# Two transformer blocks with mixed attention, pooling and feed-forward layers

A Trainium2 kernel in Tile, and a series of changes to it. Each change is traced through the code, then its result is given.

The kernel runs two transformer blocks over 1024 tokens, with each float32 operand of a projection split into a high and a low float32r part by ScalarE and a subtracting engine. `Weights` streams weight pieces in list order through two `raw` slots, which `mix_load` shares. In block 1, `pipeline` orders the stages of 48 attention units, and `weave` places projection steps, then output-projection steps, among them by cost. Attention results go through the DRAM tiles `mxd`, and `down` accumulates in PSUM and adds into the resident tile `x`. TensorE follows the written order, and the framework's tracking of tile accesses and slots orders the other engines and the DMAs.

## The inputs

The reference program's inputs, by name, type and shape:

~~~text
x: float32 [1, 1024, 1024]
mix_norm_g: float32 [1, 1024]
w_in: float32 [1, 1024, 3080]
b_forget: float32 [1, 8]
lambda_q1: float32 [1, 64]
lambda_k1: float32 [1, 64]
lambda_q2: float32 [1, 64]
lambda_k2: float32 [1, 64]
diff_norm_g: float32 [1, 128]
w_out: float32 [1, 1024, 1024]
ffn_norm_g: float32 [1, 1024]
w_gate: float32 [1, 1024, 2816]
w_up: float32 [1, 1024, 2816]
w_down: float32 [1, 2816, 1024]
final_norm_g: float32 [1024]
norm_mix_g_2: float32 [1, 1024]
w_in_2: float32 [1, 1024, 2048]
w_pool_2: float32 [1, 4, 128, 128]
pool_scale_2: float32 [1, 512]
rpb_2: float32 [1, 8, 15, 31]
w_out_2: float32 [1, 1024, 1024]
norm_mlp_g_2: float32 [1, 1024]
w_up_2: float32 [1, 1024, 4096]
w_down_2: float32 [1, 4096, 1024]
final_g_2: float32 [1024]
~~~

## The kernel

This version passes the check below. Parts that the changes do not touch are left out, as marked.

~~~python
from contextlib import ExitStack
import numpy as np
import concourse.bass as bass
import concourse.tile as tile
from concourse import mybir
from concourse.masks import make_identity
from concourse._compat import with_exitstack
F32 = mybir.dt.float32
F32R = mybir.dt.float32r
AF = mybir.ActivationFunctionType
ALU = mybir.AluOpType
PSUM = bass.MemoryType.PSUM
DRAM = bass.MemoryType.DRAM
P = 128
NT = 8
NK = 8
S = 1024
EPS = 1e-6
NEG = -1e30
LAM_INIT = 0.2
BIG = 3.0e38
LAG = 2
LEAD1 = 10.0
LEAD2 = 12.0
RES2 = 12.0
WAIT3 = 10.0
def f32(ap):
    return ap.bitcast(F32)
class Weights:
    def __init__(self, k, raw_pool, depth):
        self.k, self.raw_pool, self.depth = k, raw_pool, depth
        self.todo, self.loaded = [], []
        self.pool_low = False
    def add(self, aps):
        self.todo += aps
    def prefetch(self, depth=None):
        while self.todo and len(self.loaded) < (depth or self.depth):
            ap = self.todo.pop(0)
            n = ap.shape[-1]
            raw = self.raw_pool.tile([P, 2112], F32, tag="raw", name="raw")
            self.k.nc.sync.dma_start(raw[:, :n], ap)
            self.loaded.append((raw, n))
    def ring(self, *pools):
        self.slots = [p for p, n in pools for _ in range(n)]
    def get(self):
        self.prefetch(1)
        raw, n = self.loaded.pop(0)
        out, m = [], n // 2
        for k in range(2):
            pool = self.slots.pop(0)
            self.slots.append(pool)
            h = pool.tile([P, max(m, 1024)], F32R, tag="wh", name="wh")
            l = pool.tile([P, max(m, 1024)], F32R, tag="wl", name="wl")
            self.k.split(h[:, :m], l[:, :m], raw[:, k * m:(k + 1) * m], self.pool_low)
            out.append((h[:, :m], l[:, :m]))
        self.prefetch()
        return out
class Kern:
    def __init__(self, tc, ctx, a):
        self.tc, self.nc, self.a = tc, tc.nc, a
        nc = self.nc
        self.const = ctx.enter_context(tc.tile_pool(name="const", bufs=1))
        self.raw = ctx.enter_context(tc.tile_pool(name="rawp", bufs=2))
        self.sm = ctx.enter_context(tc.tile_pool(name="small", bufs=8))
        self.ps = ctx.enter_context(tc.tile_pool(name="ps", bufs=4, space=PSUM))
        self.dram = ctx.enter_context(tc.tile_pool(name="scr", bufs=1, space=DRAM))
        self.ident = self.const.tile([P, P], F32, name="ident")
        make_identity(nc, self.ident)
        self.mhalf = self.const.tile([P, 1], F32, name="mhalf")
        nc.vector.memset(self.mhalf, -0.5)
        self.w = Weights(self, self.raw, 2)
    def one(self):
        return self.ps.tile([P, 512], F32, tag="one", name="one", bufs=8)
    def stat(self, n=1):
        return self.sm.tile([P, n], F32, tag=f"st{n}", name="st")
    def split(self, h, l, src, pool=False):
        self.nc.scalar.activation(h, src, AF.Copy)
        (self.nc.gpsimd if pool else self.nc.vector).tensor_tensor(l, src, f32(h), ALU.subtract)
    def rstd(self, ss, width):
        v = self.stat()
        self.nc.vector.tensor_scalar(v, ss, 1.0 / width, EPS, ALU.mult, ALU.add)
        r = self.stat()
        self.nc.gpsimd.tensor_tensor(r, v, self.mhalf, ALU.pow)
        return r
    def rms(self, y, x, g, out=None, width=1024):
        ss = self.stat()
        self.nc.scalar.activation(y, x, AF.Square, accum_out=ss)
        r = self.rstd(ss, width)
        self.nc.vector.scalar_tensor_tensor(y if out is None else out, x, r, g, ALU.mult, ALU.mult)
    def gain(self, pool, i, name):
        g = pool.tile([P, 1024], F32, tag=name, name=name, bufs=1)
        self.nc.sync.dma_start(g, self.a["gains"][i:i + 1, :].partition_broadcast(P))
        return g
    def to_act(self, y, t):
        nc = self.nc
        actH, actL = self.act
        for b in range(2):
            ps = self.one()
            for j in range(4):
                k = 4 * b + j
                nc.tensor.transpose(ps[:, j * P:(j + 1) * P], y[:, k * P:(k + 1) * P], self.ident)
            v = ps.rearrange("p (k t) -> p k t", t=P)
            self.split(actH[:, 4 * b:4 * b + 4, t * P:(t + 1) * P],
                       actL[:, 4 * b:4 * b + 4, t * P:(t + 1) * P], v)
    def act_tiles(self, pool):
        aH = pool.tile([P, NK, S], F32R, name="actH")
        aL = pool.tile([P, NK, S], F32R, name="actL")
        self.act = (aH, aL)
        return aH, aL
    def proj_T(self, ps, w, cols, half, part=None):
        aH, aL = self.act
        n = 0
        for j in range(2):
            wH, wL = (y.rearrange("p (k c) -> p k c", k=4) for y in w[j])
            for w_, ac in ((wH, aH), (wH, aL), (wL, aH)):
                for k in range(4):
                    if part is None or n // 8 == part:
                        self.nc.tensor.matmul(ps, lhsT=w_[:, k, cols:cols + P],
                                              rhs=ac[:, 4 * j + k, half * 512:half * 512 + 512],
                                              start=(n == 0), stop=(n == 23))
                    n += 1
    def proj_tok(self, ps, w, t):
        aH, aL = self.act
        n = 0
        for j in range(2):
            wH, wL = (y.rearrange("p (k c) -> p k c", k=4) for y in w[j])
            for w_, ac in ((wH, aH), (wL, aH), (wH, aL)):
                for k in range(4):
                    self.nc.tensor.matmul(ps, lhsT=ac[:, 4 * j + k, t * P:(t + 1) * P], rhs=w_[:, k, :],
                                          start=(n == 0), stop=(n == 23))
                    n += 1
    def down(self, x, ops, t):
        nc = self.nc
        dst = [self.one(), self.one()]
        n, last = 0, 12 * len(ops) - 2
        for aH, aL, w in ops:
            for kk in range(2):
                wH, wL = w[kk]
                for a_, w_ in ((aH, wH), (aH, wL), (aL, wH)):
                    for h in range(2):
                        nc.tensor.matmul(dst[h], lhsT=a_[:, kk, t * P:(t + 1) * P],
                                         rhs=w_[:, h * 512:(h + 1) * 512],
                                         start=(n < 2), stop=(n >= last))
                        n += 1
        for h, p_ in enumerate(dst):
            xs = x[:, t, h * 512:(h + 1) * 512]
            nc.vector.tensor_tensor(xs, p_, xs, ALU.add)
    @staticmethod
    def weave(main, fill, reserve=0.0, lead=0.0):
        pt, ft = sum(m[1] for m in main) - lead, sum(c for _, c in fill) - reserve
        fill, pd, fd, nf = list(fill), -lead, 0.0, 0
        def one():
            nonlocal fd, nf
            g, c = fill.pop(0)
            g()
            fd += c
            nf += 1
        for f, c, *need in main:
            while need and nf < need[0]:
                one()
            f()
            pd += c
            while fill and fd / ft < pd / pt and fd < ft:
                one()
        while fill:
            one()
    def qk(self, qh, ql, khl, nk):
        out = []
        for c in range(0, nk, 512):
            w = min(512, nk - c)
            ps = self.one()[:, :w]
            self.nc.tensor.matmul(ps, lhsT=qh, rhs=khl[:, c:c + w], start=True, stop=False)
            self.nc.tensor.matmul(ps, lhsT=ql, rhs=khl[:, c:c + w], start=False, stop=True)
            out.append(ps)
        return out
# ... lines 176 to 189 left out
    def load_qk(self, pool, qd, kd, hd, bufs):
        nc = self.nc
        qh = pool.tile([P, S], F32R, tag="qh", name="qh", bufs=bufs)
        ql = pool.tile([P, S], F32R, tag="ql", name="ql", bufs=bufs)
        khl = pool.tile([P, S], F32R, tag="khl", name="khl", bufs=bufs)
        e = slice(hd * 64, (hd + 1) * 64)
        for j in range(2):
            h = slice(j * 64, (j + 1) * 64)
            nc.sync.dma_start(f32(khl)[h], kd[j, e])
            nc.sync.dma_start(f32(qh)[h], qd[0, e])
            nc.sync.dma_start(f32(ql)[h], qd[1, e])
        return qh, ql, khl
    def load_v(self, pool, vd, c0, n):
        nc = self.nc
        out = []
        kts = 1024 // n
        for j in range(NT // kts):
            v = pool.tile([P, 1024], F32R, tag="v", name="v", bufs=4)
            v = v.rearrange("p (t c) -> p t c", c=n)
            nc.sync.dma_start(f32(v), vd[:, j * kts:(j + 1) * kts, c0:c0 + n])
            out += [v[:, k, :] for k in range(kts)]
        return out
    def transposes(self, pool, pair, g):
        nc = self.nc
        out = []
        for m in range(g + 1):
# ... lines 216 to 223 left out
            ph = pool.tile([P, 512], F32R, tag="pth", name="pth", bufs=4)
            pl = pool.tile([P, 512], F32R, tag="ptl", name="ptl", bufs=4)
            self.split(ph[:, :n * P], pl[:, :n * P], ps[:, :n * P])
            out.append((ph, pl))
        return out
    def head_out(self, pool, dst, ps, odd, n, view=None):
        nc = self.nc
        lo, hi = (64, 0) if odd else (0, 64)
        tmp = pool.tile([P, n], F32, tag="htmp", name="htmp", bufs=1)
        nc.scalar.activation(tmp[lo:lo + 64, :], ps[hi:hi + 64, :n], AF.Copy)
        a, b = ps[lo:lo + 64, :n], tmp[lo:lo + 64, :]
        if view:
            a, b = view(a), view(b)
        nc.vector.tensor_tensor(dst, a, b, ALU.add)
    def evac_qk(self, pool, ps, scale):
        nc = self.nc
        h = pool.tile([P, 512], F32R, tag="sh", name="sh")
        l = pool.tile([P, 512], F32R, tag="sl", name="sl")
        nc.scalar.activation(h, ps, AF.Copy, scale=scale)
        nc.vector.scalar_tensor_tensor(l, ps, scale, f32(h), ALU.mult, ALU.subtract)
        return h, l
    def norm_load(self, pool, gi):
        nc = self.nc
        xt, ys = [None] * NT, [None] * NT
        def load(t):
            xt[t] = pool.tile([P, S], F32, tag="e", name="xt", bufs=6)
            nc.sync.dma_start(xt[t], self.a["x"][t * P:(t + 1) * P, :])
        load(0)
        g = pool.tile([P, S], F32, tag="bias", name="gmix")
# ... lines 253 to 256 left out
        def norm(t):
            if t + 3 < NT:
                load(t + 3)
            ys[t] = pool.tile([P, S], F32, tag="b", name="y")
            self.rms(ys[t], xt[t], g)
        return norm, lambda t: self.to_act(ys[t], t)
    def block1_mix(self, enter_x):
        nc, tc, a = self.nc, self.tc, self.a
        mxd = [self.dram.tile([P, S], F32, name=f"mx{i}") for i in range(8)]
        vd = [self.dram.tile([P, NT, 512], F32, name=f"vd{i}") for i in range(4)]
        qd = [self.dram.tile([2, P, S], F32, name=f"q{i}") for i in range(8)]
        kd = [self.dram.tile([2, P, S], F32, name=f"k{i}") for i in range(8)]
        cd = self.dram.tile([8, S], F32, name="cd")
        pieces = [a["wv0"], a["wv"][0], a["wqk"][0], a["wqk"][1]]
        pieces += [{"v": lambda i: a["wv"][i - 1], "f": lambda i: a["wqk"][i], "d": lambda i: a["wqk"][4 + i]}[k](i)
                   for k, i in self.FILL]
        self.w.add(pieces)
        at_ctx = tc.tile_pool(name="att", bufs=2)
        at = at_ctx.__enter__()
        cT = at.tile([P, NT, 8], F32, name="cT", bufs=1)
        lam = at.tile([P, 1], F32, name="lam", bufs=1)
        tri = at.tile([P, P], F32, name="tri", bufs=1)
        gd = at.tile([P, P], F32, name="gd", bufs=1)
        at2_ctx = tc.tile_pool(name="att2", bufs=2)
        with tc.tile_pool(name="act", bufs=1, side="right") as apool, \
                tc.tile_pool(name="w1", bufs=2, side="right") as wp, \
                tc.tile_pool(name="stage", bufs=2, side="right") as st:
            self.act_tiles(apool)
            with tc.tile_pool(name="w1b", bufs=2, side="right") as wpb:
                self.w.ring((wp, 2), (wpb, 2))
                self.w.depth, self.w.pool_low = 1, True
                norm, trans = self.norm_load(at, 0)
                for t in range(NT):
                    norm(t)
                    if t == 1:
                        w = self.w.get()
                self.w.depth = 2
                lf = at.tile([P, NT, 8], F32, name="lf", bufs=1)
                for t in range(NT + LAG):
                    if t < NT:
                        trans(t)
                    if t == 5:
                        w1 = self.w.get()
                        self.w.pool_low = False
                    if t >= LAG:
                        self.proj_v(st, w, vd, 0, t - LAG, lf)
# ... lines 303 to 305 left out
                self.lambda_(at, lam)
                for t in range(NT):
                    self.proj_v(st, w1, vd, 1, t, lf)
                    if t == 1:
                        finish = self.forget(at, lf, cT, cd)
                    if t == 3:
                        w = self.w.get()
                for n in range(2):
                    for f, _ in self.proj_qk(st, qd, kd, n, w):
                        f()
                    w = None
                    if n == 0:
                        w = self.w.get()
                        finish()
            at2 = at2_ctx.__enter__()
            self.w.ring((wp, 2))
            fill, done = [], {("f", 0): 0, ("f", 1): 0}
            for kind, i in self.FILL:
                if kind == "v":
                    fill += self.proj_v_all(st, vd, i)
                else:
                    fill += self.proj_qk(st, qd, kd, i if kind == "f" else 4 + i)
                done[kind, i] = len(fill)
            fox = lambda i: self.fox_pair(at, at2, i, qd[i], kd[i], vd, cd, cT, tri, mxd[i], done["f", i])
            diff = lambda h: self.diff_head(at, at2, h, qd[4 + h], kd[4 + h], vd, gd, lam, mxd[4 + h], done["d", h])
            units = fox(0) + fox(1) + diff(0) + fox(2) + diff(1) + fox(3) + diff(2) + diff(3)
            steps = self.pipeline(units)
            cut = next(n for n, m in enumerate(steps) if m[2:] and m[2] == len(fill))
            self.weave(steps[:cut], fill, 0.0, -LEAD1)
        x = enter_x()
        steps = [m[:2] for m in steps[cut:]]
        self.weave(steps, self.w_out_early(x, mxd, (0, 1, 2), self.ops), RES2, LEAD2)
        self.ops[3] = self.mix_load(mxd, 3)
        at2_ctx.__exit__(None, None, None)
        at_ctx.__exit__(None, None, None)
        return x, mxd
    FILL = (("v", 2), ("d", 0), ("f", 2), ("d", 1), ("f", 3), ("v", 3), ("d", 2), ("d", 3))
    def proj_v(self, st, w, vd, pc, t, lf=None):
        nc = self.nc
        width = 264 if pc == 0 else 256
        ps = self.one()
        self.proj_tok(ps[:, :width], w, t)
        vt = st.tile([P, 512], F32R, tag="sh", name="vt")
# ... lines 349 to 359 left out
    def proj_v_all(self, st, vd, pc):
        w = []
        def f(t):
            if t == 0:
                w.append(self.w.get())
            self.proj_v(st, w[0], vd, pc, t)
        return [(lambda t=t: f(t), 2.6) for t in range(NT)]
    def proj_qk(self, st, qd, kd, i, w=None):
        nc = self.nc
        state = {"w": w}
        def f(qi, half, part):
            if state["w"] is None:
                state["w"] = self.w.get()
            if part == 0:
                state["ps"] = self.one()
            ps = state["ps"]
            self.proj_T(ps, state["w"], qi * P, half, part)
            if part == 2:
                hl = self.evac_qk(st, ps, 0.125 if qi == 0 else 1.0)
                for x in range(2):
                    nc.sync.dma_start((qd, kd)[qi][i][x, :, half * 512:(half + 1) * 512], f32(hl[x]))
        return [(lambda q=q, h=h, p=p: f(q, h, p), 1.73) for q in range(2) for h in range(2) for p in range(3)]
    def lambda_(self, vp, lam):
        nc, a = self.nc, self.a
        lv_ = vp.tile([P, 256], F32, tag="htmp", name="lv", bufs=1)
        lv = lv_.rearrange("p (a b) -> p a b", a=4)
        nc.sync.dma_start(lv_, a["lams"][0:1, :].partition_broadcast(P))
        prod = vp.tile([P, 64], F32, tag="dt1", name="lprod", bufs=1)
        e = []
        for j in range(2):
            acc = self.stat()
            nc.vector.tensor_tensor_reduce(prod, lv[:, 2 * j, :], lv[:, 2 * j + 1, :], op0=ALU.mult, op1=ALU.add,
                                           scale=1.0, scalar=0.0, accum_out=acc)
            ex = self.stat()
            nc.scalar.activation(ex, acc, AF.Exp)
            e.append(ex)
        nc.vector.tensor_tensor(lam, e[0], e[1], ALU.subtract)
        nc.vector.tensor_scalar(lam, lam, LAM_INIT, None, ALU.add)
    def forget(self, at, lfT, cT, cd):
        nc, a = self.nc, self.a
        mk = lambda nm: at.tile([8, S], F32, tag="e", name=nm, bufs=6)
        lf = mk("lf")
        for t in range(0, NT, 4):
            pf = self.one()
            for k in range(4):
                nc.tensor.transpose(pf[:8, k * P:(k + 1) * P], lfT[:, t + k, :], self.ident)
            nc.vector.tensor_copy(lf[:, t * P:(t + 4) * P], pf[:8, :])
        b = at.tile([8, 1], F32, tag="bf", name="bf", bufs=1)
        nc.sync.dma_start(b, a["b_forget"])
        z, u, t1, t2, t3 = mk("z"), mk("u"), mk("t1"), mk("t2"), mk("t3")
        nc.vector.tensor_scalar(z, lf, b, None, ALU.add)
        nc.scalar.activation(u, z, AF.Abs)
        nc.scalar.activation(u, u, AF.Exp, scale=-1.0)
        nc.vector.tensor_scalar(t1, u, 1.0, None, ALU.add)
        nc.scalar.activation(t2, t1, AF.Ln)
        nc.vector.tensor_scalar(t1, t1, 1.0, None, ALU.subtract)
        nc.vector.tensor_tensor(t1, u, t1, ALU.subtract)
        nc.scalar.activation(t3, t2, AF.Exp, scale=-1.0)
        nc.vector.tensor_tensor(t1, t1, t3, ALU.mult)
        nc.vector.tensor_tensor(t2, t2, t1, ALU.add)
        nc.vector.tensor_scalar(z, z, 0.0, None, ALU.min)
        nc.vector.tensor_tensor(z, z, t2, ALU.subtract)
        nc.vector.memset(t3, 0.0)
        nc.vector.tensor_tensor_scan(u, z, t3, 0.0, ALU.add, ALU.add)
        nc.vector.tensor_scalar(t1, u, -1.0, None, ALU.mult)
        nc.sync.dma_start(cd, t1)
        def finish():
            ps = self.one()
            for t in range(NT):
                nc.tensor.transpose(ps[:, t * 8:t * 8 + 8], u[:, t * P:(t + 1) * P], self.ident[:8, :8])
            nc.vector.tensor_copy(cT.rearrange("p t h -> p (t h)"), ps[:, :64])
        return finish
    GROUPS = (3, 0, 2, 1)
    @staticmethod
    def pipeline(units):
        out = []
        n = len(units)
        get = lambda k, j: units[k][j] if 0 <= k < n and len(units[k]) > j else []
        for k in range(-2, n + 5):
            out += get(k + 2, 4)
            s1, s2, s3, s4 = get(k, 0), get(k - 2, 1), get(k - 3, 2), get(k - 4, 3)
            h = (len(s1) + 1) // 2
            out += s1[:h] + s2 + s3[:1] + s1[h:] + s4 + s3[1:]
        return out
    def fox_pair(self, at, at2, i, qd, kd, vd, cd, cT, tri, mxd, need):
# ... lines 445 to 447 left out
        def load(hd):
            h = 2 * i + hd
            nc_row = at.tile([P, S], F32, tag="bias", name="negc")
            nc.sync.dma_start(nc_row, cd[h:h + 1, :].partition_broadcast(P))
            st[hd] = self.load_qk(at2, qd, kd, hd, 3) + (self.load_v(at2, vd[i // 2], (h % 4) * P, P), nc_row)
        def scores(u, hd, g, q):
            if u["first"] and hd == 0 and q == 0:
                st["mix"] = at2.tile([P, S], F32, tag="mix", name="mix", bufs=1)
# ... lines 456 to 460 left out
            b = at.tile([P, S], F32, tag="b", name="b")
# ... lines 462 to 464 left out
            e = at.tile([P, S], F32, tag="e", name="e", bufs=6)
# ... lines 466 to 468 left out
        def values(u, hd, g):
            v = st[hd][3]
            o = self.one()
            for kt in range(2 * g + 2):
                full = kt < 2 * g + 1
                off = (kt % 2) * 256
                for x in range(2):
                    p_ = u["pts"][kt // 2][x]
                    last = kt == 2 * g + 1 and x == 1
                    nc.tensor.matmul(o[:, :256] if full else o[:, 128:256], lhsT=v[kt],
                                     rhs=p_[:, off:off + (256 if full else 128)],
                                     start=(kt == 0 and x == 0), stop=last)
            self.head_out(at, st["mix"][hd * 64:(hd + 1) * 64, g * 256:(g + 1) * 256], o, hd == 1, 256)
            if hd == 1 and g == self.GROUPS[-1]:
                nc.sync.dma_start(mxd, st["mix"])
        for hd in range(2):
            for g in self.GROUPS:
                u = {"e": [], "first": g == self.GROUPS[0]}
                def trans(u=u, g=g):
                    u["pts"] = self.transposes(at2, u["e"], g)
                qc = lambda q: 0.12 * (2 * g + q + 1)
                units.append(([(lambda u=u, hd=hd, g=g, q=q: scores(u, hd, g, q), qc(q)) for q in range(2)],
                              [(trans, 0.11 * (4 * g + 3))],
                              [(lambda u=u, hd=hd, g=g: values(u, hd, g), 0.22 * (2 * g + 2))],
                              [], [(lambda hd=hd: load(hd), 0.0, need)] if u["first"] else []))
        return units
    def diff_head(self, at, at2, h, qd, kd, vd, gd, lam, mxd, need):
# ... lines 496 to 498 left out
        def load():
            st["al"] = at.tile([P, S], F32, tag="bias", name="alibi")
            nc.sync.dma_start(st["al"], self.a["alibi"][:, h, :])
            st["qk"] = [self.load_qk(at2, qd, kd, c, 3) for c in range(2)]
            st["v"] = self.load_v(at2, vd[2 + h // 2], (h % 2) * 256, 256)
        def scores(u, g, q, c):
            if u["first"] and q == 0 and c == 0:
                st["mix"] = at2.tile([P, S], F32, tag="mix", name="mix", bufs=1)
# ... lines 507 to 511 left out
            if c == 0:
                e = at.tile([P, S], F32, tag="e", name="e", bufs=6)
            else:
                e = at.tile([P, S], F32, tag="b", name="e1")
            r = self.softmax_exp(ps, st["al"][:, S - nk:], e[:, :nk])
            if c == 0:
                u["e"].append(e)
                u["r"] = r
            else:
# ... lines 521 to 524 left out
        def values(u, g, q):
            qt = 2 * g + q
            o = self.one()
            for kt in range(qt + 1):
# ... lines 529 to 531 left out
                for x in range(2):
                    nc.tensor.matmul(o[:, :256], lhsT=u["pts"][kt // 2][x][:, n * P:(n + 1) * P], rhs=st["v"][kt],
                                     start=(kt == 0 and x == 0), stop=(kt == qt and x == 1))
            t1 = at.tile([P, P], F32, tag="dt1", name="dt1", bufs=1)
            t2 = at.tile([P, P], F32, tag="dt2", name="dt2", bufs=4)
            nc.scalar.activation(t1, o[:, 128:256], AF.Copy)
            nc.vector.tensor_tensor(t1, o[:, :128], t1, ALU.add)
            ss = self.stat()
            nc.scalar.activation(t2, t1, AF.Square, accum_out=ss)
            r = self.rstd(ss, 128)
            nc.vector.scalar_tensor_tensor(t2, t1, r, gd, ALU.mult, ALU.mult)
            u["o"].append(t2)
        def turn(u, g):
            tp = self.one()
            for q in range(2):
                nc.tensor.transpose(tp[:, q * P:(q + 1) * P], u["o"][q], self.ident)
            nc.scalar.activation(st["mix"][:, 2 * g * P:(2 * g + 2) * P], tp[:, :256], AF.Copy)
            if g == self.GROUPS[-1]:
                nc.sync.dma_start(mxd, st["mix"])
        for g in self.GROUPS:
            u = {"e": [], "o": [], "first": g == self.GROUPS[0]}
            def trans(u=u, g=g):
                u["pts"] = self.transposes(at2, u["e"], g)
            units.append(([(lambda u=u, g=g, q=q, c=c: scores(u, g, q, c), 0.12 * (2 * g + q + 1))
                           for q in range(2) for c in range(2)],
                          [(trans, 0.11 * (4 * g + 3))],
                          [(lambda u=u, g=g, q=q: values(u, g, q), 0.22 * (2 * g + q + 1)) for q in range(2)],
                          [(lambda u=u, g=g: turn(u, g), 0.22)],
                          [(load, 0.0, need)] if u["first"] else []))
        return units
    def mix_load(self, mxd, c, pool=False):
        m = self.raw.tile([P, 2112], F32, tag="raw", name="mixin")
        m = m[:, :2048].rearrange("p (k t) -> p k t", k=2)
        for kk in range(2):
            self.nc.sync.dma_start(m[:, kk, :], mxd[2 * c + kk])
        mh, ml = self.ahal()
        self.split(mh, ml, m, pool)
        return mh, ml
    def mix_ops(self, mxd, c):
        return self.mix_load(mxd, c) + (self.w.get(),)
    def w_out(self, x, mxd, cs):
        ops = {}
        def f(c, t):
            if t == 0:
                ops[c] = self.mix_ops(mxd, c)
            self.down(x, [ops[c]], t)
        return [(lambda c=c, t=t: f(c, t), 2.6) for c in cs for t in range(NT)]
    def w_out_early(self, x, mxd, cs, ops):
        def f(c, t):
            if c == cs[0] and t == 0:
                for k in cs[:2]:
                    ops[k] = self.mix_load(mxd, k)
            if t == 0:
                ops[c] += (self.w.get(),)
            if c == cs[0]:
                self.nc.sync.dma_start(x[:, t, :], self.a["x"][t * P:(t + 1) * P, :])
            if t == 4 and c + 1 not in ops and c != cs[-1]:
                ops[c + 1] = self.mix_load(mxd, c + 1, True)
            self.down(x, [ops[c]], t)
        return [(lambda c=c, t=t: f(c, t), 2.6) for c in cs for t in range(NT)]
    def ahal(self):
        return (self.ap.tile([P, 2, S], F32R, tag="ah", name="ah"),
                self.ap.tile([P, 2, S], F32R, tag="al", name="al"))
    def down_norm(self, pool, x, ops, gains, names, lag=3, final=None):
        gs = [self.gain(pool, i, n) for i, n in zip(gains, names)]
        ys = []
        def trans(t):
            if final is None:
                self.to_act(ys[t], t)
        for t in range(NT):
            self.down(x, ops, t)
            if len(gs) > 1:
                y = pool.tile([P, S], F32, tag="y", name="y")
                self.rms(y, x[:, t, :], gs[0], out=x[:, t, :])
            y = pool.tile([P, S], F32, tag="y", name="y")
            self.rms(y, x[:, t, :], gs[-1])
            ys.append(y)
            if final is not None:
                self.nc.sync.dma_start(final[t * P:(t + 1) * P, :], y)
            if t >= lag:
                trans(t - lag)
        return [lambda t=t: trans(t) for t in range(NT - lag, NT)]
    def ffn(self, x, n_f, gated, tail):
        nc, tc = self.nc, self.tc
        with tc.tile_pool(name="tf", bufs=2) as tp:
            pend = None
            nch = n_f // 2
            for c in range(nch):
                ah, al = self.ahal()
                ws = [self.w.get()]
                if gated:
                    ws.append(self.w.get())
                order = [(kk, half) for kk in range(2) for half in range(2)]
                if c == 0:
                    order = [(0, 0), (1, 0), (0, 1), (1, 1)]
                for n, (kk, half) in enumerate(order):
                    sl = slice(half * 512, half * 512 + 512)
                    f = tp.tile([P, 512], F32, tag="f", name="f")
                    m = tp.tile([P, 512], F32, tag="m", name="m")
# ... lines 631 to 641 left out
                    self.split(ah[:, kk, sl], al[:, kk, sl], m)
                    if c == 0 and n < 2:
                        for g in tail[n * 2:n * 2 + 2]:
                            g()
                if c == nch - 1:
                    return [pend + (self.w.get(),), (ah, al, self.w.get())]
                if pend:
                    op = pend + (self.w.get(),)
                    for t in range(NT):
                        self.down(x, [op], t)
                pend = (ah, al)
    def block2_mix(self, x, mxd, tail, st, w_out_start):
        nc, tc, a = self.nc, self.tc, self.a
        vnd = self.dram.tile([4, 64, 4, 1024], F32, name="vn")
        qd = [self.dram.tile([2, P, S], F32, name=f"nq{i}") for i in range(4)]
        kd = [self.dram.tile([2, P, S], F32, name=f"nk{i}") for i in range(4)]
        with tc.tile_pool(name="na", bufs=2, side="right") as at:
            for pc in range(2):
                w = self.w.get()
                for t in range(NT):
                    if pc == 0 and t >= NT - len(tail):
                        tail[t - (NT - len(tail))]()
                    ps = self.one()
                    self.proj_tok(ps[:, :256], w, t)
                    vt = st.tile([P, 512], F32R, tag="sh", name="vt")
# ... lines 667 to 672 left out
            for i in range(2):
                for f, _ in self.na_proj(at, st, qd, kd, i):
                    f()
            units, fill = [], []
            for i in range(4):
                units += self.na_pair(at, i, qd[i], kd[i], vnd, mxd[4 + i])
            for i in (2, 3):
                fill += self.na_proj(at, st, qd, kd, i)
# ... lines 681 to 687 left out
    def na_proj(self, at, st, qd, kd, i):
        nc = self.nc
        state = {"w": None}
        def f(qi, half, part):
            if state["w"] is None:
                state["w"] = self.w.get()
            if part == 0:
                state["ps"] = self.one()
            ps = state["ps"]
            self.proj_T(ps, state["w"], qi * P, half, part)
            if part < 2:
                return
            h = st.tile([P, 512], F32R, tag="sh", name="sh")
            l = st.tile([P, 512], F32R, tag="sl", name="sl")
            f = at.tile([P, 512], F32, tag="ws", name="sf", bufs=1)
            if qi == 0:
                fv = f.rearrange("p (j r c) -> p r j c", j=4, r=8)
                pv = ps.rearrange("p (r j c) -> p r j c", r=8, j=4)
                nc.scalar.activation(fv, pv, AF.Copy, scale=0.125)
            else:
                fv = f.rearrange("p (g c r) -> p g r c", g=2, r=4)
                pv = ps.rearrange("p (g r c) -> p g r c", g=2, r=4)
                nc.scalar.activation(fv, pv, AF.Copy)
            self.split(h, l, f)
            for x, sx in ((0, h), (1, l)):
                d, src = (qd, kd)[qi][i][x], f32(sx)
                if qi == 0:
                    d = d.rearrange("e (j f c) -> e j f c", j=4, f=2)[:, :, half, :]
                    src = src.rearrange("e (j c) -> e j c", j=4)
                else:
                    d = d[:, half * 512:(half + 1) * 512]
                nc.sync.dma_start(d, src)
        return [(lambda q=q, h=h, p=p: f(q, h, p), 1.73) for q in range(2) for h in range(2) for p in range(3)]
    def na_pair(self, at, i, qd, kd, vnd, mxd):
# ... lines 722 to 724 left out
        def load(hd):
            if hd == 0:
                st["mix"] = at.tile([P, S], F32, tag="mix", name="mix", bufs=2)
            st[hd] = self.load_qk(at, qd, kd, hd, 2)
        def scores(u, hd, j):
# ... lines 730 to 735 left out
            bias = at.tile([P, 2, 384], F32, tag="nbias", name="nbias")
            nc.sync.dma_start(bias.rearrange("p a b -> p (a b)"), self.a["nab"][h, j])
            u["v"] = at.tile([P, 4, P], F32R, tag="nv", name="nv", bufs=3)
            nc.sync.dma_start(f32(u["v"]), vnd[:, b0:b0 + 32, :, h * P:(h + 1) * P].rearrange("g c r e -> (c r) g e"))
            e = u["e"] = at.tile([P, 2, 384], F32, tag="ne", name="ne", bufs=3)
# ... lines 741 to 748 left out
        def trans(u):
            u["pts"] = []
            for blocks in (((0, 1), (1, 0), (0, 2), (1, 1)), ((0, 0), (1, 2))):
                tp = self.one()
                n = len(blocks) * P
                for m, (hf, kb) in enumerate(blocks):
                    nc.tensor.transpose(tp[:, m * P:(m + 1) * P], u["e"][:, hf, kb * P:(kb + 1) * P], self.ident)
                ph = at.tile([P, n], F32R, tag=f"nph{n}", name="nph", bufs=n // 256)
                pl = at.tile([P, n], F32R, tag=f"npl{n}", name="npl", bufs=n // 256)
                self.split(ph, pl, tp[:, :n])
                u["pts"].append((ph, pl))
        def values(u, hd, j):
            o = self.one()
            plan = [(1, 0, 0, 256, 0), (2, 0, 256, 256, 0), (0, 1, 0, 128, 0), (3, 1, 128, 128, 128)]
            for m, (g, s, off, n, col) in enumerate(plan):
                for x in range(2):
                    nc.tensor.matmul(o[:, col:col + n], lhsT=u["v"][:, g, :], rhs=u["pts"][s][x][:, off:off + n],
                                     start=(m == 0 and x == 0), stop=(m == 3 and x == 1))
            mix = st["mix"]
            dst = mix[hd * 64:(hd + 1) * 64].rearrange("p (r jj c) -> p r jj c", jj=4, c=16)[:, :, j, :]
            self.head_out(at, dst, o, hd == 1, 256, view=lambda t: t.rearrange("p (r c) -> p r c", c=16))
            if hd == 1 and j == 3:
                nc.sync.dma_start(mxd, mix)
        for hd in range(2):
            for j in range(4):
                u = {}
                units.append(([(lambda u=u, hd=hd, j=j: scores(u, hd, j), 0.65)],
                              [(lambda u=u: trans(u), 0.65)],
                              [(lambda u=u, hd=hd, j=j: values(u, hd, j), 0.87)]))
        return units
    def pool_mix(self, at, st, mxd):
        nc, a = self.nc, self.a
        wf = at.tile([P, 512], F32, tag="ws", name="wpf", bufs=1)
        nc.sync.dma_start(wf, a["wpool"])
        wh = at.tile([P, 512], F32R, name="wph", bufs=1)
        wl = at.tile([P, 512], F32R, name="wpl", bufs=1)
        self.split(wh, wl, wf)
        psc = at.tile([P, 4], F32, name="psc", bufs=1)
        nc.sync.dma_start(psc, a["pscale"])
        rc = at.tile([P, 64], F32, name="rc", bufs=1)
        nc.sync.dma_start(rc, a["rcount"].partition_broadcast(P))
        state = {}
        def proj(g, half, part):
            if g % 2 == 0 and half == 0 and part == 0:
                state["w"] = self.w.get()
            if half == 0 and part == 0:
                u = state["u"] = at.tile([P, 1040], F32, tag="u", name="u", bufs=1)
# ... lines 796 to 806 left out
            s = at.tile([P, 1040], F32, tag="ws", name="ws", bufs=1)
            m = 1039
            nc.vector.tensor_tensor(s[:, :m], u[:, 0:m], u[:, 1:m + 1], ALU.add)
            step = 2
            while step < win:
                m -= step
                nc.vector.tensor_tensor(s[:, :m], s[:, 0:m], s[:, step:m + step], ALU.add)
                step *= 2
            off = 8 - win // 2
            edge = at.tile([P, 16], F32, tag="edge", name="edge")
# ... lines 817 to 826 left out
            for half in range(2):
                mh = st.tile([P, 512], F32R, tag="sh", name="pmh")
                ml = st.tile([P, 512], F32R, tag="sl", name="pml")
                self.split(mh, ml, um[:, half * 512:half * 512 + 512])
                state["hl"].append((mh, ml))
        def mixg(g):
            mix = at.tile([P, S], F32, tag="mix", name="mix", bufs=2)
            for half in range(2):
                sl = slice(half * 512, half * 512 + 512)
                mh, ml = state["hl"][half]
                ps = self.one()
                for n, (w_, m2) in enumerate(((wh, mh), (wh, ml), (wl, mh))):
                    nc.tensor.matmul(ps, lhsT=w_[:, g * P:(g + 1) * P], rhs=m2, start=(n == 0), stop=(n == 2))
                nc.scalar.activation(mix[:, sl], ps, AF.Copy, scale=psc[:, g:g + 1])
            nc.sync.dma_start(mxd[g], mix)
        out = []
        for g in range(4):
            steps = [(lambda g=g, h=h, p=p: proj(g, h, p), 1.73) for h in range(2) for p in range(3)]
            if g:
                steps.insert(5, (lambda g=g: mixg(g - 1), 1.3))
            out += steps
        return out, (lambda: mixg(3), 1.3)
    def run(self, out):
        nc, tc, a = self.nc, self.tc, self.a
        ex = ExitStack()
        ex.enter_context(tc.manual_schedule(engines={mybir.EngineType.PE}))
        def enter_x():
            xp = ex.enter_context(tc.tile_pool(name="xres", bufs=1, side="right"))
            wH = ex.enter_context(tc.tile_pool(name="wH", bufs=3, side="right"))
            self.app = tc.tile_pool(name="ahal", bufs=2, side="right")
            self.ap = self.app.__enter__()
            self.w.ring((wH, 3))
            self.wH, self.w.pool_low = wH, True
            x = xp.tile([P, NT, S], F32, name="x")
            self.w.add([a["wo"][i] for i in range(4)])
            self.w.depth, self.ops = 1, {}
            return x
        x, mxd = self.block1_mix(enter_x)
        gu, dn = [a["wgu"][i] for i in range(22)], [a["wdn"][i] for i in range(11)]
        wl = gu[:2]
        for c in range(10):
            wl += gu[2 * c + 2:2 * c + 4] + [dn[c]]
        self.w.add(wl + [dn[10]])
        st2 = ex.enter_context(tc.tile_pool(name="st2", bufs=2))
        wH = self.wH
        actp = tc.tile_pool(name="act2", bufs=1)
        self.act_tiles(actp.__enter__())
        with tc.tile_pool(name="nf", bufs=3) as npool:
            ops = [self.ops[3] + (self.w.get(),)]
            self.w.depth, self.w.pool_low = 2, False
            with tc.tile_pool(name="wX", bufs=1) as wX:
                self.w.ring((wH, 3), (wX, 1))
                tail = self.down_norm(npool, x, ops, [1], ["gffn"])
                ops = self.ffn(x, 22, True, tail)
                self.w.add([a["w2"][i] for i in range(8)])
                tail = self.down_norm(npool, x, ops, [2, 3], ["gfin", "gmix2"])
        self.app.__exit__(None, None, None)
        self.w.ring((wH, 3))
        mxd2 = [self.dram.tile([P, S], F32, name=f"my{i}") for i in range(8)]
        def w_out_start():
            actp.__exit__(None, None, None)
            self.ap = ex.enter_context(tc.tile_pool(name="ahal2", bufs=2))
            wX2 = ex.enter_context(tc.tile_pool(name="wX2", bufs=1))
            self.w.ring((wH, 3), (wX2, 1))
            self.w.add([a["wo2"][i] for i in range(4)])
            up, dn = [a["wup2"][i] for i in range(16)], [a["wdn2"][i] for i in range(16)]
            wl = up[:1]
            for c in range(15):
                wl += up[c + 1:c + 2] + [dn[c]]
            self.w.add(wl + [dn[15]])
            return self.mix_ops(mxd2, 0)
        self.block2_mix(x, mxd2, tail, st2, w_out_start)
        self.act_tiles(ex.enter_context(tc.tile_pool(name="act3", bufs=1, side="right")))
        with tc.tile_pool(name="nf2", bufs=3) as npool:
            for f, _ in self.w_out(x, mxd2, (1, 2)):
                f()
            ops = [self.mix_ops(mxd2, 3)]
            tail = self.down_norm(npool, x, ops, [4], ["gmlp"])
            ops = self.ffn(x, 32, False, tail)
            self.down_norm(npool, x, ops, [5], ["gfinal"], final=out)
        ex.close()
@with_exitstack
def body(ctx: ExitStack, tc: tile.TileContext, out, a):
    Kern(tc, ctx, a).run(out)
def _pieces(w, cols):
    w = w[:, cols]
    return w.reshape(8, P, w.shape[1]).transpose(1, 0, 2).reshape(P, -1)
def _down(w):
    n = w.shape[0] // 256
    return w.reshape(n, 2, P, w.shape[1]).transpose(0, 2, 1, 3).reshape(n, P, -1)
# ... lines 917 to 935 left out
def _layouts(i):
    A = {k: np.asarray(v) for k, v in i.items()}
# ... lines 938 to 976 left out
def kernel(**inputs):
# ... lines 978 to 982 left out
    for name, a in _layouts(inputs).items():
        arrays[f"in_{name}_dram"] = a
        args[name] = nc.dram_tensor(f"in_{name}_dram", a.shape, mybir.dt.from_np(a.dtype), kind="ExternalInput").ap()
    out = nc.dram_tensor("out_0_dram", (S, 1024), F32, kind="ExternalOutput").ap()
# ... lines 987 to 991 left out
~~~

## The check

Each version is built for the chip and then run in the instruction-level simulator with its race detector on. The run must end, and the outputs must be finite and agree with the reference within bounds. A version can fail by a data race (a PSUM bank conflict among them), a semaphore race, a deadlock, NaN or inf, wrong values, a read of memory that it has not written, or a refusal by the build. The simulator fills memory that was never written with NaN and refuses most reads of bytes that still belong to an earlier tile. Tile gives a tile its slot at its first write; tiles of one tag take their slots in the order in which the code first writes them, while other ready work may be reordered; a deadlock over slots is found when the kernel is built.

## Change 1, to the kernel above

~~~diff
--- before.py
+++ after.py
@@ -22,7 +22,7 @@
 LAG = 2
 LEAD1 = 10.0
 LEAD2 = 12.0
-RES2 = 12.0
+RES2 = 6.0
 WAIT3 = 10.0
 def f32(ap):
     return ap.bitcast(F32)
@@ -583,8 +583,6 @@
                     ops[k] = self.mix_load(mxd, k)
             if t == 0:
                 ops[c] += (self.w.get(),)
-            if c == cs[0]:
-                self.nc.sync.dma_start(x[:, t, :], self.a["x"][t * P:(t + 1) * P, :])
             if t == 4 and c + 1 not in ops and c != cs[-1]:
                 ops[c + 1] = self.mix_load(mxd, c + 1, True)
             self.down(x, [ops[c]], t)
@@ -858,6 +856,8 @@
             self.w.ring((wH, 3))
             self.wH, self.w.pool_low = wH, True
             x = xp.tile([P, NT, S], F32, name="x")
+            for t in range(NT):
+                nc.sync.dma_start(x[:, t, :], a["x"][t * P:(t + 1) * P, :])
             self.w.add([a["wo"][i] for i in range(4)])
             self.w.depth, self.ops = 1, {}
             return x
~~~

The change moves the eight loads of `x[:, t, :]` from `w_out_early` into `enter_x`, ahead of the queueing of the `wo` pieces, and lowers `RES2` from 12.0 to 6.0. Two things are to be checked: whether the loads into `x` wait for the last use of the right-side tiles whose bytes it takes, and whether each `mxd` tile is stored before `mix_load` reads it under the new pacing.

`act`, the first right-side pool, holds `actH` and `actL`, 32 KiB per partition each. `xres` opens on that side once `act`, `w1` and `stage` have closed, and `x` needs 8 x 1024 x 4 bytes = 32 KiB. `weave` ends in `while fill:`, so every `proj_v` and `proj_qk` step stands before `enter_x`. The first write of `x` is still a load, which takes the slot behind those releases. All that the projections need is loaded or written earlier in the code, so no circle forms, and each `down` follows the load of its slice.

The main steps from `cut` cost 39.36, and `LEAD2` lets no fill step run before 12.0 of it. `fox(3)`'s last `values`, which stores `mxd[3]`, ends at 3.73; `mxd[0]` to `mxd[2]`, `mxd[4]` and `mxd[5]` are stored before `cut`. `RES2` = 6.0 puts 22 of the 24 fill steps among the main steps instead of 20. `c != cs[-1]` keeps `mxd[6]` and `mxd[7]` out of them: `self.ops[3] = self.mix_load(mxd, 3)` stands after the weave and both stores.

Verdict: it passes the check.

Result: the version passed the check.

## Change 2, to the kernel above

~~~diff
--- before.py
+++ after.py
@@ -21,7 +21,7 @@
 BIG = 3.0e38
 LAG = 2
 LEAD1 = 10.0
-LEAD2 = 12.0
+LEAD2 = 8.0
 RES2 = 12.0
 WAIT3 = 10.0
 def f32(ap):
@@ -270,7 +270,7 @@
         pieces = [a["wv0"], a["wv"][0], a["wqk"][0], a["wqk"][1]]
         pieces += [{"v": lambda i: a["wv"][i - 1], "f": lambda i: a["wqk"][i], "d": lambda i: a["wqk"][4 + i]}[k](i)
                    for k, i in self.FILL]
-        self.w.add(pieces)
+        self.w.add(pieces + [a["wo"][i] for i in range(4)])
         at_ctx = tc.tile_pool(name="att", bufs=2)
         at = at_ctx.__enter__()
         cT = at.tile([P, NT, 8], F32, name="cT", bufs=1)
@@ -321,6 +321,8 @@
             self.w.ring((wp, 2))
             fill, done = [], {("f", 0): 0, ("f", 1): 0}
             for kind, i in self.FILL:
+                if (kind, i) == self.FILL[-1]:
+                    fill.append((lambda: setattr(self.w, "depth", 1), 0.0))
                 if kind == "v":
                     fill += self.proj_v_all(st, vd, i)
                 else:
@@ -332,9 +334,10 @@
             steps = self.pipeline(units)
             cut = next(n for n, m in enumerate(steps) if m[2:] and m[2] == len(fill))
             self.weave(steps[:cut], fill, 0.0, -LEAD1)
+        mix0 = self.mix_raw(mxd, 0)
         x = enter_x()
         steps = [m[:2] for m in steps[cut:]]
-        self.weave(steps, self.w_out_early(x, mxd, (0, 1, 2), self.ops), RES2, LEAD2)
+        self.weave(steps, self.w_out_early(x, mxd, (0, 1, 2), self.ops, mix0), RES2, LEAD2)
         self.ops[3] = self.mix_load(mxd, 3)
         at2_ctx.__exit__(None, None, None)
         at_ctx.__exit__(None, None, None)
@@ -559,11 +562,15 @@
                           [(lambda u=u, g=g: turn(u, g), 0.22)],
                           [(load, 0.0, need)] if u["first"] else []))
         return units
-    def mix_load(self, mxd, c, pool=False):
+    def mix_raw(self, mxd, c):
         m = self.raw.tile([P, 2112], F32, tag="raw", name="mixin")
         m = m[:, :2048].rearrange("p (k t) -> p k t", k=2)
         for kk in range(2):
             self.nc.sync.dma_start(m[:, kk, :], mxd[2 * c + kk])
+        return m
+    def mix_load(self, mxd, c, pool=False, m=None):
+        if m is None:
+            m = self.mix_raw(mxd, c)
         mh, ml = self.ahal()
         self.split(mh, ml, m, pool)
         return mh, ml
@@ -576,12 +583,11 @@
                 ops[c] = self.mix_ops(mxd, c)
             self.down(x, [ops[c]], t)
         return [(lambda c=c, t=t: f(c, t), 2.6) for c in cs for t in range(NT)]
-    def w_out_early(self, x, mxd, cs, ops):
+    def w_out_early(self, x, mxd, cs, ops, mix0):
         def f(c, t):
             if c == cs[0] and t == 0:
-                for k in cs[:2]:
-                    ops[k] = self.mix_load(mxd, k)
-            if t == 0:
+                ops[c] = self.mix_load(mxd, c, m=mix0) + (self.w.get(),)
+            elif t == 0:
                 ops[c] += (self.w.get(),)
             if c == cs[0]:
                 self.nc.sync.dma_start(x[:, t, :], self.a["x"][t * P:(t + 1) * P, :])
@@ -858,8 +864,7 @@
             self.w.ring((wH, 3))
             self.wH, self.w.pool_low = wH, True
             x = xp.tile([P, NT, S], F32, name="x")
-            self.w.add([a["wo"][i] for i in range(4)])
-            self.w.depth, self.ops = 1, {}
+            self.ops = {}
             return x
         x, mxd = self.block1_mix(enter_x)
         gu, dn = [a["wgu"][i] for i in range(22)], [a["wdn"][i] for i in range(11)]
~~~

The change queues the `wo` pieces with block 1's weights, sets `depth` to 1 in a fill step, loads `mix0` before `enter_x`, defers `ops[1]` to `t == 4`, and lowers `LEAD2`. Two things are to be checked: whether the two `raw` slots serve `mix0` and the prefetched pieces without a circular wait, and whether each `mxd` tile is stored before `mix_raw` reads it.

At the `get` of `("d", 2)`, `depth` is 2, so `prefetch` leaves the last `wqk` piece and `wo[0]` in the two `raw` slots. The new fill step sets `depth` to 1. The `get` of `("d", 3)` then splits its piece, keeps `wo[0]` as the one loaded piece and fetches nothing, and `mix0` takes the slot just given back. The first `w_out_early` step splits `mix0`, `get` splits `wo[0]`, and only then is `wo[1]` loaded. At `t == 4` chunk 1 takes the other slot. Each further load has its slot's release earlier in the code.

`cut` stands at the head of round `k` = 42, where unit 44's `load` is emitted. `mxd[0]` and `mxd[1]` are complete by round 18, when unit 15's `values` run, so `mix_raw` before `enter_x` is late enough. `mxd[3]` is stored 3.73 into the remaining main cost, and no fill step runs before 8.0. `mxd[5]` is stored in round 35. `mxd[6]` and `mxd[7]` are read after the weave.

Verdict: it passes the check.

Result: the version passed the check.

## Change 3, on top of change 1

~~~diff
--- before.py
+++ after.py
@@ -580,10 +580,10 @@
         def f(c, t):
             if c == cs[0] and t == 0:
                 for k in cs[:2]:
-                    ops[k] = self.mix_load(mxd, k)
+                    ops[k] = self.mix_load(mxd, k, True)
             if t == 0:
                 ops[c] += (self.w.get(),)
-            if t == 4 and c + 1 not in ops and c != cs[-1]:
+            if t == 4 and c + 1 not in ops:
                 ops[c + 1] = self.mix_load(mxd, c + 1, True)
             self.down(x, [ops[c]], t)
         return [(lambda c=c, t=t: f(c, t), 2.6) for c in cs for t in range(NT)]
~~~

The change passes `True` as `pool` to the first two `mix_load` calls in `w_out_early` and drops the `c != cs[-1]` condition from the prefetch at `t == 4`. Two things are to be checked: whether the two `ah` and `al` slots serve every `mix_load`, including `block1_mix`'s own for `ops[3]`, and whether `mxd[6]` and `mxd[7]` are stored before any `mix_load` reads them.

`ahal` has two slots per tag. Chunks 0 and 1 take them; chunk 2 follows chunk 0's last `down`, and the new chunk 3 load at `c` = 2, `t` = 4 follows chunk 1's. The load of `ops[3]` after the weave follows chunk 2's last `down`. `True` only moves the subtraction of SBUF operands to GpSimd. The slots serve all five loads.

`mxd[6]` is stored by unit 43's `turn` in round `k` = 47, and `mxd[7]` by unit 47's `turn` in round 51, the last main step, cost 0.22. The main steps cost 39.36, so `pt` = 27.36, and `ft` = 62.4 - 6.0 = 56.4. The step `c` = 2, `t` = 4 starts at `fd` = 20 x 2.6 = 52.0, a ratio of 0.922. Round 49 ends with `pd` = 25.38, a ratio of 0.928, so the step runs there, two rounds before the store.

`mix_load(mxd, 3)` therefore reads `mxd[7]` wholly unwritten, which is NaN. A chip would not be harmed: the load after the weave replaces that `ops[3]` before any `down` uses it.

Verdict: it produces NaN or inf.

Result: the version produced NaN or inf.

~~~text
NonfiniteError: mx7_85 has 131072 nan elements, 100%
~~~

## Change 4, on top of change 2

~~~diff
--- before.py
+++ after.py
@@ -864,7 +864,10 @@
             self.w.ring((wH, 3))
             self.wH, self.w.pool_low = wH, True
             x = xp.tile([P, NT, S], F32, name="x")
-            self.ops = {}
+            for t in range(NT):
+                nc.sync.dma_start(x[:, t, :], a["x"][t * P:(t + 1) * P, :])
+            self.w.add([a["wo"][i] for i in range(4)])
+            self.w.depth, self.ops = 1, {}
             return x
         x, mxd = self.block1_mix(enter_x)
         gu, dn = [a["wgu"][i] for i in range(22)], [a["wdn"][i] for i in range(11)]
~~~

The change makes `enter_x` load `x`, add the four `wo` pieces to `self.w` and set `depth` to 1, leaving the earlier queueing and the loads in `w_out_early` in place. Two things are to be checked: whether every `self.w.get()` returns the piece its caller expects, and whether each load of `x[:, t, :]` precedes the first `down` that adds into that slice.

In the version it starts from, `self.w.add(pieces + [a["wo"][i] for i in range(4)])` already queues `wo`. After the `get` of `("d", 3)`, `loaded` is `wo[0]` and `todo` is `wo[1]` to `wo[3]`. `enter_x` now appends `wo[0]` to `wo[3]` again, seven entries in `todo`. The three chunks of `w_out_early` draw `wo[0]`, `wo[1]` and `wo[2]`, and `ops = [self.ops[3] + (self.w.get(),)]` draws `wo[3]`. `run` appends `wgu` and `wdn` behind the second four. In `ffn` at `c` = 0, `ws = [self.w.get()]` and `ws.append(self.w.get())` therefore receive `wo[0]` and `wo[1]` in place of `wgu[0]` and `wgu[1]`.

`x` is loaded twice from the same rows. The second load of `x[:, t, :]` stands in the `c == cs[0]` step ahead of that step's `down`, and no other `down` has touched the slice by then, so the residual is right.

The pieces pass as weights without any size or slot complaint, but every `get` from the first `ffn` onwards is four entries behind. The feed-forward layers and block 2 multiply by the wrong matrices.

Verdict: it gives wrong values.

Result: the version gave wrong values.

~~~text
output 0 (1, 1024, 1024): relative error 1.348e+00 (under 2e-2 is asked for); farthest at (0, 14, 98): 6.995035648345947 for -12.572941780090332
~~~

## Change 5, on top of change 1

~~~diff
--- before.py
+++ after.py
@@ -856,8 +856,6 @@
             self.w.ring((wH, 3))
             self.wH, self.w.pool_low = wH, True
             x = xp.tile([P, NT, S], F32, name="x")
-            for t in range(NT):
-                nc.sync.dma_start(x[:, t, :], a["x"][t * P:(t + 1) * P, :])
             self.w.add([a["wo"][i] for i in range(4)])
             self.w.depth, self.ops = 1, {}
             return x
~~~

The change removes from `enter_x` the loop of `dma_start` calls that copies `a["x"]` into `x[:, t, :]`, leaving the tile's allocation and the `wo` queueing. Two things are to be checked: whether `x` gets its slot only after the earlier tiles on its bytes are released, and whether every `x[:, t, :]` holds the input before `down` reads it as `xs`.

`act` holds `actH` and `actL`, 32 KiB per partition each, as the first right-side pool. It closes after the first `weave` has emitted every projection, and `xres` opens next on that side with the 32 KiB of `x`. The bytes of `x` are thus bytes of the activations, and all reads of those stand earlier in the code. The release before reuse holds for whatever writes `x` first.

In the version it starts from, `w_out_early` has no load of `x`; the loop in `enter_x` was its only source. Once that loop is gone, the first access is in `down` for `c` = 0, `t` = 0: `nc.vector.tensor_tensor(xs, p_, xs, ALU.add)` with `xs = x[:, t, h * 512:(h + 1) * 512]`. The one instruction reads `xs` and is also the first write of the tile. No `dma_start` into `x` and no memset of it stands between the last write of the activations and this read.

VectorE therefore asks for bytes that still belong to the earlier activation tile. A chip would add leftover activation values in place of the residual input, so the fault is real there too.

Verdict: it reads memory that it has not written, or goes out of bounds.

Result: the version read memory that it had not written, or went out of bounds.

~~~text
RuntimeError: Attempt to read data for sbuf tensor x_5917 (id: 1142) accessed memory that's potentially conflicting with
  - actL_124 (line 107, id: 13)
~~~
